# A change to a kernel

A Trainium2 kernel in raw Bass. Each change is traced through the code before it is run; then its result is given, and at the end why.

## The inputs

From the reference program:

~~~python
D_MODEL = 2048
BATCH = 1
SEQ = 256
DEPTH = 1
DEC_BATCH = 8
DEC_SEQ = 8
PAST_LEN = 2048
PAGE_SIZE = 128
MIX_WIDTH = D_MODEL
LRU_WIDTH = MIX_WIDTH // 2
LRU_HEADS = 8
LRU_BLOCK = LRU_WIDTH // LRU_HEADS
CONV_W = 4
LRU_C = 8.0
ATTN_WIDTH = MIX_WIDTH - LRU_WIDTH
HEAD_DIM = 128
N_HEADS = ATTN_WIDTH // HEAD_DIM
N_KV_HEADS = 2
GROUP = N_HEADS // N_KV_HEADS
WINDOW = 128
ROPE_THETA = 10000.0
D_FF = 5504
N_MOD = 9
EPS = 1e-6
NEG = -1e30
IN_SPLITS = (LRU_WIDTH, 2 * LRU_WIDTH, 2 * LRU_WIDTH + N_HEADS * HEAD_DIM,
             2 * LRU_WIDTH + (N_HEADS + N_KV_HEADS) * HEAD_DIM)
IN_COLS = 2 * LRU_WIDTH + (N_HEADS + 2 * N_KV_HEADS) * HEAD_DIM
kernel_name = 'hymba_rglru_swa_macaron_step'
_drawn_inputs = setup_inputs
def setup_inputs(seed: int = 0) -> dict:
    key = jax.random.key(seed)
    ks = iter(jax.random.split(key, 40))
    f32 = jnp.float32
    L = DEPTH
    def nrm(shape, scale):
        return jax.random.normal(next(ks), shape, f32) * scale
    u = jax.random.uniform(next(ks), (L, LRU_WIDTH), f32, 0.9, 0.999)
    return {
        'x_prompt': nrm((BATCH, SEQ, D_MODEL), 1.0),
        'x_sample': nrm((DEC_BATCH, DEC_SEQ, D_MODEL), 1.0),
        'c_prompt': nrm((BATCH, D_MODEL), 1.0),
        'c_sample': nrm((DEC_BATCH, D_MODEL), 1.0),
        'state_conv': nrm((L, DEC_BATCH, CONV_W - 1, LRU_WIDTH), 1.0),
        'state_lru': nrm((L, DEC_BATCH, LRU_WIDTH), 0.5),
        'cache_k_win': nrm((L, DEC_BATCH, WINDOW, N_KV_HEADS, HEAD_DIM), 1.0),
        'cache_v_win': nrm((L, DEC_BATCH, WINDOW, N_KV_HEADS, HEAD_DIM), 1.0),
        'ada_w': nrm((L, D_MODEL, N_MOD * D_MODEL), 0.5 * D_MODEL ** -0.5),
        'ada_b': nrm((L, N_MOD * D_MODEL), 0.02),
        'norm_ffn1': 1.0 + nrm((L, D_MODEL), 0.05),
        'norm_mix': 1.0 + nrm((L, D_MODEL), 0.05),
        'norm_ffn2': 1.0 + nrm((L, D_MODEL), 0.05),
        'ffn1_w_gate': nrm((L, D_MODEL, D_FF), D_MODEL ** -0.5),
        'ffn1_w_up': nrm((L, D_MODEL, D_FF), D_MODEL ** -0.5),
        'ffn1_w_down': nrm((L, D_FF, D_MODEL), D_FF ** -0.5),
        'w_in': nrm((L, D_MODEL, IN_COLS), D_MODEL ** -0.5),
        'conv_w': nrm((L, CONV_W, LRU_WIDTH), CONV_W ** -0.5),
        'conv_b': nrm((L, LRU_WIDTH), 0.02),
        'lru_w_a': nrm((L, LRU_HEADS, LRU_BLOCK, LRU_BLOCK), LRU_BLOCK ** -0.5),
        'lru_b_a': nrm((L, LRU_HEADS, LRU_BLOCK), 0.02),
        'lru_w_x': nrm((L, LRU_HEADS, LRU_BLOCK, LRU_BLOCK), LRU_BLOCK ** -0.5),
        'lru_b_x': nrm((L, LRU_HEADS, LRU_BLOCK), 0.02),
        'lru_lambda': jnp.log(u) - jnp.log1p(-u),
        'attn_sinks': nrm((L, N_HEADS), 1.0),
        'w_out': nrm((L, MIX_WIDTH, D_MODEL), MIX_WIDTH ** -0.5),
        'ffn2_w_gate': nrm((L, D_MODEL, D_FF), D_MODEL ** -0.5),
        'ffn2_w_up': nrm((L, D_MODEL, D_FF), D_MODEL ** -0.5),
        'ffn2_w_down': nrm((L, D_FF, D_MODEL), D_FF ** -0.5),
        'norm_final': 1.0 + nrm((D_MODEL,), 0.05),
    }
def setup_inputs(seed=0):
    import zlib
    import numpy as np
    out = dict(_drawn_inputs(seed))
    spreads = {}
    factors = {'norm_ffn1': 7.835, 'norm_ffn2': 7.506, 'lru_b_a': 8.0, 'lru_b_x': 8.0, 'attn_sinks': 8.0}
    for name, (base, spread) in spreads.items():
        noise = np.random.default_rng([zlib.crc32(name.encode()), seed]).standard_normal(out[name].shape)
        drawn = base * np.exp(spread * noise) if base else spread * noise
        out[name] = __import__('jax').numpy.asarray(drawn.astype(out[name].dtype))
    for name, factor in factors.items():
        out[name] = (out[name] * factor).astype(out[name].dtype)
    return out
~~~

## The kernel

This version passes the check below. Parts that the changes do not touch are left out, as marked.

~~~python
from contextlib import ExitStack
import concourse.bass as bass
from concourse import mybir
ALU = mybir.AluOpType
ACT = mybir.ActivationFunctionType
AX = mybir.AxisListType
F32 = mybir.dt.float32
F32R = mybir.dt.float32r
P = 128
D = 2048
KB = D // P
SEQ = 256
NB = 8
DS = 8
SAMP = NB * DS
T = SEQ + SAMP
NC_ = NB + 1
D_FF = 5504
FB = D_FF // P
CB = 8
# ... lines 21 to 23 left out
LH = LRU // P
CONV = 4
NH = 8
NKV = 2
GRP = NH // NKV
WIN = 128
N_MOD = 9
# ... lines 31 to 35 left out
MODS = 8
SPLIT = 4
UNIT = 1024
# ... lines 39 to 42 left out
PASSES, E = 8, 2
# ... lines 44 to 71 left out
def mixer_plan():
    order = [(24 + kv, "k", kv, 0) for kv in range(NKV)] + [(26 + kv, "v", kv, 0) for kv in range(NKV)]
    for kv in range(NKV):
        order += [(16 + GRP * kv + h, "q", kv, h) for h in range(GRP)]
        for h in range(GRP):
            order += [(GRP * kv + h, "x", kv, h), (LH + GRP * kv + h, "y", kv, h)]
    groups, gates, freed, by = [], {}, [], {"V": G_MIX, "A": 0}
    for _, kind, kv, h in order:
# ... lines 80 to 83 left out
        for _ in range(3 if of_head is not None else 1):
            who = "A" if kind in "xy" else "V"
            by[who] += 1
            freed.append((who, by[who]))
    return [o[0] for o in order], [o[1:] for o in order], groups, gates, freed
# ... lines 89 to 94 left out
def tail_plan():
    order = [(0, 1, 2) if q % 2 == 0 else (1, 0, 2) for q in range(4)]
    places, by, done = {}, {"A": 0, "V": 0}, {}
    for q in range(4):
        for i, t in enumerate(order[q]):
            who = "A" if (3 * q + i) % 2 == 0 else "V"
            by[who] += 1
            done[q, t] = (who, by[who])
            places[q, t] = (4, 5, 6, 0, 1, 2, 3)[(3 * q + i) % 7]
    return order, places, done
Y_ORDER, Y_BANK, Y_DONE = tail_plan()
TOK_DMAS = 2 + 2 * NB
C_NORM, C_CW, C_CB, C_BA, C_BX, C_LAM, C_ADAB = 0, 64, 96, 104, 112, 120, 128
C_SCONV = C_ADAB + N_MOD * KB
C_SLRU = C_SCONV + NB * 3 * LH
N_PRM = C_SLRU + NB * LH
# ... lines 111 to 118 stand in the diff
        ('k_sample', (1, NB, WIN, NKV, P)), ('v_sample', (1, NB, WIN, NKV, P))]
def build(nc, io):
    ctx = ExitStack()
    with ctx:
        def sb(name, shape, dt=F32):
            return ctx.enter_context(nc.sbuf_tensor(name, shape, dt))
        def sem(name):
            return ctx.enter_context(nc.semaphore(name))
        raw = sb("raw", [P, RAW, UNIT])
        mod_raw = sb("mod_raw", [P, MODS // 2, UNIT])
        hi = sb("hi", [P, SPLIT, UNIT], F32R)
        lo = sb("lo", [P, SPLIT, UNIT], F32R)
        x = sb("x", [P, KB, T])
        with nc.sbuf_tensor("h_hi", [P, KB, T], F32R) as h_hi, nc.sbuf_tensor("h_lo", [P, KB, T], F32R) as h_lo:
            pass
        h_free = sb("h_free", [P, 2 * KB * T])
        mod = sb("mod", [P, N_MOD * KB, NC_])
        prm = sb("prm", [P, N_PRM])
# ... lines 137 to 157 left out
        h_samp, at = carve(at, KB, SAMP)
# ... lines 159 to 162 left out
        diag, _ = carve(at, 3, P)
        sq, at = carve(at, 2, T)
        mod_raw_2, ffn_end = carve(at, MODS // 2, UNIT)
        part, _ = carve(0, 2, CB, T)
        prods = (prod, xn[:, 0:2, :], silu_g, prod)
        x_tok, _ = carve(0, 3, D)
        x_first = sq[:, 0:E, 0:SEQ]
        c_tok, _ = carve(3 * D, D)
        y_tok, _ = carve(0, 3, D)
# ... lines 172 to 174 left out
        ck_t, at = carve(at, NB, P)
        q_p, at = carve(at, GRP, SEQ)
        q_s, at = carve(at, NB, GRP, DS)
# ... lines 178 to 181 left out
        v_t, _ = carve(at, NKV, T)
        xb_p, at = carve(at, 3 + SEQ)
        xb_s, at = carve(at, NB, 3 + DS)
# ... lines 185 to 191 left out
        a_s, at = carve(at, NB, 1 + DS)
        u_p, at = carve(at, SEQ)
        u_s, at = carve(at, NB, 1 + DS)
        hs_p, at = carve(at, SEQ)
        hs_s, at = carve(at, NB, 1 + DS)
        st, at = carve(at, 288)
        at = early = max(at, ffn_end)
        tables, at = carve(at, 2 * 3 * P + 4 + 2 * T)
        ck_tok, at = carve(at, NB, P)
        cv_tok, at = carve(at, NB, P)
# ... lines 202 to 206 left out
        mod_raw_3, _ = carve(early, MODS // 2, UNIT)
        st_rows = mod_raw_2[:, 0, 0:3 * P]
        mask_p = tables[:, 0:3 * P]
        mask_s = [tables[:, 3 * P + (P + SAMP) * b:3 * P + (P + SAMP) * (b + 1)] for b in range(2)]
        group_of = tables[:, 6 * P:6 * P + 4]
        cos = tables[:, 6 * P + 4:6 * P + 4 + T]
        sin = tables[:, 6 * P + 4 + T:6 * P + 4 + 2 * T]
# ... lines 214 to 226 left out
        sink_pick = small[:, 74:78]
        eps = small[:, 78:79]
        warm = small[:, 79:80]
        final_norm = small[:, 80:96]
        rstd_tok, ms_tok = sp_e[:, 0:3], sp_q[:, 0:3]
        psum = ctx.enter_context(nc.psum_tensor("ps", [P, 8, 512], F32))
        acc = [psum[:, b, 0:T] for b in range(ACC)]
        B_MOD, B_MODT, B_NORM = 4, 6, 7
        B_SCORE, B_PT, B_TOK, B_O = 4, 5, 6, 7
        B_LAST = ACC - 1
        landed = [sem(f"landed{i}") for i in range(RAW)]
        mod_landed = [sem(f"mod_landed{i}") for i in range(MODS)]
        spare_landed = [sem(f"spare_landed{i}") for i in range(2)]
        mod_used = sem("mod_used")
        hi_done = sem("hi_done")
        lo_done = sem("lo_done")
# ... lines 243 to 249 stand in the diff
        prod_ready = sem("prod_ready")
        c_silu, c_turned, c_ready = map(sem, ("c_silu", "c_turned", "c_ready"))
        x_turned, x_moved = sem("x_turned"), sem("x_moved")
        first_squares, first_rms, first_root, diag_ready, root_spread = map(
            sem, ("first_squares", "first_rms", "first_root", "diag_ready", "root_spread"))
        all_scaled, pair_done, pool_prod = sem("all_scaled"), sem("pair_done"), sem("pool_prod")
        blank, first_scaled = sem("blank"), sem("first_scaled")
        mod_row_ready = sem("mod_row_ready")
        mod_turned = sem("mod_turned")
        mod_half = sem("mod_half")
        mod_done = sem("mod_done")
        x_done = sem("x_done")
        squared = sem("squared")
        summed = sem("summed")
        ms_ready, rms_ready, rstd_ready = sem("ms_ready"), sem("rms_ready"), sem("rstd_ready")
        samp_scaled = sem("samp_scaled")
        scale_ready = sem("scale_ready")
        xn_ready, h_hi_ready, h_ready = map(sem, ("xn_ready", "h_hi_ready", "h_ready"))
        samp_ready, samp_hi_ready, samp_lo_ready = map(sem, ("samp_ready", "samp_hi_ready", "samp_lo_ready"))
        silu_ready, a_hi_ready, a_ready = map(sem, ("silu_ready", "a_hi_ready", "a_ready"))
        swapped_ready, rope_done, tok_turned, tok_ready, tok_stored = map(
            sem, ("swapped_ready", "rope_done", "tok_turned", "tok_ready", "tok_stored"))
        ck_turned, ck_ready = sem("ck_turned"), sem("ck_ready")
        scored, masked, maxed, exp_done, probs_ready, pt_turned, pt_copied, o_ready, o_copied = map(
            sem, ("scored", "masked", "maxed", "exp_done", "probs_ready", "pt_turned", "pt_copied", "o_ready", "o_copied"))
        xc_ready, gates_ready, gate_acts, gel_z, gel_t, lru_done, state_saved = map(
# ... lines 276 to 280 left out
        xg_ready, y_turned, y_copied, y_copied_2 = sem("xg_ready"), sem("y_turned"), sem("y_copied"), sem("y_copied_2")
# ... lines 282 to 285 left out
        stored = sem("stored")
# ... lines 287 to 308 left out
        def bank(g):
            return acc[g % ACC]
        def sample(v):
            return v[:, SEQ:T].rearrange("p (b s) -> p b s", s=DS)
        def sample_part(n, k):
            if n == 0:
                return (k // E + 1, k + E) if k % E == 0 else None
            starts = (0, 1, Q, 2 * Q, 3 * Q)
            if k not in starts:
                return None
            i = starts.index(k)
            return PASSES + len(starts) * (n - 1) + i + 1, (starts + (KB,))[i + 1]
        def unit_floats(u):
            for first in (U_F1, U_F2):
                at = first + 4 * CH_U + TAIL * 4
                if at <= u < at + KB // 2:
# ... lines 325 to 334 stand in the diff
            def load(u, turns, name, unit, floats=UNIT):
                if u >= RAW or turns is not None:
                    sp.wait_ge(lo_done, plus(u - RAW + 1, turns, RAW))
                sp.dma_start(raw_slot(u)[:, 0:floats], io[name][bass.ds(unit * P, P), :]).then_inc(landed[u % RAW], 16)
            ada = io['ada_units']
            def mod_load(n, place, group):
                if isinstance(group, int) and group == 33:
                    sp.wait_ge(mod_used, 31 * MODS + n + 1)
                elif not isinstance(group, int) or group > 0:
                    sp.wait_ge(mod_used, group * MODS + (n + 1 - MODS))
                sp.dma_start(mod_slot(n, group), ada[bass.ds(place * (MODS * P) + n * P, P), :]).then_inc(mod_landed[n], 16)
            def spare_load(n, group):
                row = (group * MODS + n) * P
                sp.dma_start(spare_slot(n, group), ada[row:row + P, :]).then_inc(spare_landed[group == 35], 16)
            def ffn(u0, layer, with_mod):
                gate, up, down, down_tail = (f"ffn{layer}_{part}_units" for part in ("gate", "up", "down", "tail"))
# ... lines 351 to 367 left out
                def chunk(u, turns, c, group, mod_up, mod_down):
                    with sp.Fori(0, 4) as i:
                        up_pair(u, turns + i * 2, c * CB + i * 2, group + i if mod_up else None)
                    u += CB * 4
                    with sp.Fori(0, 2) as i:
# ... lines 373 to 382 left out
                if with_mod:
                    with sp.Fori(1, 4) as c:
# ... lines 385 to 388 left out
                    with sp.Fori(2, 4) as i:
# ... lines 390 to 392 left out
                    sp.wait_ge(unit_done, u)
# ... lines 394 to 396 left out
                else:
# ... lines 398 to 400 left out
                    with sp.Fori(1, 4) as i:
                        up_pair(u0, i * 2, i * 2, None)
                    with sp.Fori(0, 2) as i:
                        down_eight(u0 + CB * 4, i * 2, 0, i * CB, None)
                    with sp.Fori(1, 4) as c:
# ... lines 406 to 408 left out
                for n in parts:
                    mod_load(n, group, group)
            def head_unit(u):
                if u < PASSES * 4:
                    e, i = u // 4, u % 4
                    load(u, None, ('ffn1_gate_units', 'ffn1_up_units')[i % 2], 2 * e + i // 2)
                else:
                    n = u - PASSES * 4
                    load(u, None, 'ffn1_down_units', n)
            sp.dma_start(ident[:, :], io['identity']).then_inc(ident_in, 16)
            for t in range(2):
                sp.dma_start(x_tok[:, t, :], io['x_prompt'][0, t * P:(t + 1) * P, :]).then_inc(x_in[t], 16)
            sp.dma_start(x_tok[0:SAMP, 2, :], io['x_sample'].rearrange("b s n -> (b s) n")).then_inc(x_in[2], 16)
            head_group(0, range(MODS))
            for u in range(3):
                head_unit(u)
# ... lines 425 to 430 stand in the diff
                head_group(e + 1, range(6, MODS))
                for u in range(4 * e + 4, 4 * e + 7):
                    head_unit(u)
            for u in range(PASSES * 4 + 3, PASSES * 4 + KB):
                n = u - PASSES * 4
                head_unit(u)
                if n % 4 == 0:
                    head_group(8 + n // 4, range(MODS))
            head_group(12, range(MODS))
            ffn(U_F1, 1, True)
            for unit in range(8):
                load(U_MIX + unit, None, 'in_units', unit)
            for n in range(4, MIX_BLOCKS):
                for half in range(2):
                    load(U_MIX + 2 * n + half, None, 'in_units', 2 * n + half)
                if n == 6:
                    for part in range(MODS // 2):
                        mod_load(part, 34, 34)
                if n == 12:
                    sp.wait_ge(tok_ready, NKV)
                    sp.dma_start(io['v_prompt'][0, 0], tok[:, 1]).then_inc(tok_stored, 16)
                    sp.dma_start(io['k_prompt'][0, 0], tok[:, 3]).then_inc(tok_stored, 16)
                    for b in range(NB):
                        rows = slice(b * DS, (b + 1) * DS)
                        sp.dma_start(io['v_sample'][0, b, WIN - DS:], tok[rows, 2]).then_inc(tok_stored, 16)
                        sp.dma_start(io['k_sample'][0, b, WIN - DS:], tok[rows, 4]).then_inc(tok_stored, 16)
            for i in range(4):
                for unit in range(8 * i, 8 * (i + 1)):
                    load(U_OUT + unit, None, 'out_units', unit)
                if i == 2:
                    sp.wait_ge(masked, 12)
                    sp.wait_ge(o_ready, 12)
                    sp.wait_ge(gates_ready, LH)
                    for part in range(MODS // 2, MODS):
                        mod_load(part, 34, 34)
            sp.wait_ge(h_ready, 3 * KB)
            sp.wait_ge(state_saved, LH)
            for part in range(MODS):
                spare_load(part, 35)
            ffn(U_F2, 2, False)
            for q in range(4):
                cols = slice(4 * q * P, 4 * (q + 1) * P)
                for t in Y_ORDER[q]:
                    who, count = Y_DONE[q, t]
                    if q == 3 and who == "A":
                        continue
                    sp.wait_ge(y_copied if who == "A" else y_copied_2, count)
                    sp.dma_start(y_rows(q, t), y_tok[0:P if t < 2 else SAMP, t, cols]).then_inc(stored, 16)
            sp.wait_ge(stored, 12 * 16)
            sp.wait_ge(tok_stored, TOK_DMAS * 16)
            sp.wait_ge(cache_stored, 2 * 16)
            sp.wait_ge(state_stored, 5 * 16)
        @block.tensor
        def _(pe):
            mm = nc.tensor.matmul
            def turn(out, in_, n):
                return nc.tensor.transpose(out, in_, ident[0:n, 0:n])
            def arrive(u, turns):
                pe.wait_ge(lo_done, plus(u + 1, turns, RAW))
            def free_bank(g, gturns, freed_before=0):
                if g - ACC - freed_before >= 0 or gturns is not None:
                    pe.wait_ge(dve_freed, plus(g - ACC + 1 - freed_before, gturns, ACC))
            def products(out, u, j, cols, col, r_hi, r_lo, first, last):
                w_hi = hi_slot(u)[:, j * cols + col:j * cols + col + P]
                w_lo = lo_slot(u)[:, j * cols + col:j * cols + col + P]
# ... lines 496 to 498 left out
            def mod_unit(part, group):
# ... lines 500 to 507 left out
                for j in range(2):
                    for h in range(2):
                        rows = slice(32 * (2 * j + h), 32 * (2 * j + h + 1))
# ... lines 511 to 520 left out
            def warm_up(b, times):
                for _ in range(times):
# ... lines 523 to 530 left out
            def turn_x(t, b):
                per, width = (4, P) if t < 2 else (8, SAMP)
# ... lines 533 to 561 left out
            pe.wait_ge(ident_in, 16)
# ... lines 563 to 581 left out
            def pass_unit(e, i):
# ... lines 583 to 585 left out
                if u == 0:
                    pe.wait_ge(x_moved, X_MOVES)
                    pe.wait_ge(samp_lo_ready, 1)
                    order = [(j, m) for j in range(E) for m in range(4)]
                else:
                    order = [(j, m) for m in range(4) for j in range(E)]
                for n, (j, m) in enumerate(order):
# ... lines 593 to 766 left out
            def token_major(kv):
# ... lines 768 to 776 left out
                turn(psum[0:SAMP, B_TOK, 3 * P:4 * P], v_t[:, kv, SEQ:T], P)
                turn(psum[0:SAMP, B_O, 0:P], k_t[:, kv, SEQ:T], P).then_inc(tok_turned, 1)
# ... lines 779 to 788 left out
            def scores(kv, t):
# ... lines 790 to 799 left out
                else:
# ... lines 801 to 804 left out
                    last = mm(out[:, P:P + SAMP], q_s[:, b0:b0 + 4, :, :].rearrange("p b g s -> p (b g s)"),
                              k_t[:, kv, SEQ:T], start=True, stop=True)
                last.then_inc(scored, 1)
            def turn_probs(kv, t):
# ... lines 809 to 818 left out
                else:
                    turn(out[:, 0:P], score[:, 0:P], P)
                    last = turn(out[0:SAMP, P:2 * P], score[:, P:P + SAMP], P)
                last.then_inc(pt_turned, 1)
            def values(kv, t):
# ... lines 824 to 834 left out
                else:
                    if t == GRP:
                        pe.wait_ge(cv_in, 16 * (kv + 1))
                    mm(out[:, 0:P], tok[0:SAMP, 2, kv, :], probs_t[0:SAMP, P:2 * P], start=True, stop=False)
# ... lines 839 to 908 left out
            def turn_y(q):
                for i, t in enumerate(Y_ORDER[q]):
                    n = 3 * q + i
                    rows = P if t < 2 else SAMP
# ... lines 913 to 917 left out
                    if n >= 7:
                        who, count = Y_DONE[(n - 7) // 3, Y_ORDER[(n - 7) // 3][(n - 7) % 3]]
                        pe.wait_ge(y_copied if who == "A" else y_copied_2, count)
# ... lines 921 to 925 left out
            def token_sums(src, b):
                for t in range(3):
                    rows = P if t < 2 else SAMP
# ... lines 929 to 937 left out
                turn_y(q)
        @block.scalar
        def _(act):
            run = nc.scalar.activation
            chained = [0]
            def chain(instruction):
                chained[0] += 1
                instruction.then_inc(act_chain, 1)
                act.wait_ge(act_chain, chained[0])
            def split(u, turns=None):
                n = unit_floats(u)
                act.wait_ge(landed[u % RAW], plus(16 * (u // RAW + 1), turns, 16))
                run(hi_slot(u)[:, 0:n], raw_slot(u)[:, 0:n], ACT.Copy).then_inc(hi_done, 1)
            def finished(u, turns=None):
                act.wait_ge(unit_done, plus(u + 1, turns, RAW))
            def copy_mod():
# ... lines 954 to 959 stand in the diff
                act.wait_ge(ready, count)
                if (n - 1) * KB + m >= 2:
                    act.wait_ge(summed, SUMMED[n] + m - 1)
                run(sq[:, m % 2, :], x[:, m, :], ACT.Square).then_inc(squared, 1)
            def root_table():
                run(warm, eps, ACT.Sqrt)
            def rms(n):
                act.wait_ge(ms_ready, n)
                run(rms_t, psum[:, B_NORM, 0:T], ACT.Sqrt, bias=eps, scale=1.0 / D).then_inc(rms_ready, 1)
            def modulate(n, sh, first, end, u=None):
                for k in range(first, end):
                    if u is not None and k in EARLY:
                        finished(u + EARLY.index(k))
                        split(u + EARLY.index(k) + SPLIT)
                    act.wait_ge(xn_ready, n * KB + k + 1)
                    run(h_hi[:, k, 0:SEQ], xn[:, k % 3, 0:SEQ], ACT.Identity,
# ... lines 976 to 994 left out
            run(rstd_tok, ms_tok, ACT.Sqrt, bias=eps, scale=1.0 / D).then_inc(first_rms, 1)
# ... lines 996 to 1138 left out
            def evacuate(n):
# ... lines 1140 to 1148 left out
                if kind == "x":
# ... lines 1150 to 1152 left out
                    run(xb_s[:, :, 3:3 + DS], sample(src), ACT.Copy).then_inc(act_freed, 1)
# ... lines 1154 to 1165 left out
            def gate_functions(kv, h):
# ... lines 1167 to 1170 left out
                chain(run(a_s[:, :, 1:1 + DS], sample(th_r), ACT.Exp, scale=m4, bias=m4))
# ... lines 1172 to 1180 left out
            def copy_probs(kv, t):
# ... lines 1182 to 1184 left out
                else:
                    run(probs_t[:, 0:P], psum[:, B_PT, 0:P], ACT.Copy)
                    run(probs_t[0:SAMP, P:2 * P], psum[0:SAMP, B_PT, P:2 * P], ACT.Copy).then_inc(pt_copied, 1)
            def copy_values(kv, t):
# ... lines 1189 to 1191 left out
                else:
                    for g in range(GRP):
                        src = psum[:, B_O, 0:P].rearrange("p (b g s) -> p g b s", g=GRP, s=DS)[:, g]
                        dst = mix[:, LH + GRP * kv + g, SEQ + 32 * (t - GRP):SEQ + 32 * (t - GRP + 1)]
                        last = run(dst.rearrange("p (b s) -> p b s", s=DS), src, ACT.Copy)
                    last.then_inc(o_copied, 1)
            def exponents(kv, t):
# ... lines 1199 to 1204 left out
                else:
                    run(score[:, 0:P + SAMP], score[:, 0:P + SAMP], ACT.Exp, bias=neg_top[:, 0:1], accum_out=den[:, 0:1])
# ... lines 1207 to 1292 left out
            copy_group(35)
            act.wait_ge(st_turned, 1)
            run(st_rows[:, 0:2 * P], psum[:, B_PT, 0:2 * P], ACT.Copy)
            run(st_rows[0:32, 2 * P:3 * P], psum[0:32, B_PT, 2 * P:3 * P], ACT.Copy).then_inc(st_copied, 1)
            ffn(U_F2, G_F2, X_F2, 3, False)
            act.wait_ge(tok_part, 2)
            act.wait_ge(tok_ms, 2)
            for t in range(3):
                rows = P if t < 2 else SAMP
                last = run(rstd_tok[0:rows, t:t + 1], psum[0:rows, B_LAST, t:t + 1], ACT.Sqrt, bias=ms_tok[0:rows, t:t + 1],
                           scale=1.0 / D)
            last.then_inc(tok_rms, 1)
            act.wait_ge(tok_rstd, 1)
            for q in range(4):
                for i, t in enumerate(Y_ORDER[q]):
                    if Y_DONE[q, t][0] == "A":
                        act.wait_ge(y_turned, 3 * q + i + 1)
# ... lines 1310 to 1316 stand in the diff
        def _(dve):
            v = nc.vector
            chained = [0]
            def chain(instruction):
                chained[0] += 1
                instruction.then_inc(dve_chain, 1)
                dve.wait_ge(dve_chain, chained[0])
            def split(u, turns=None):
                n = unit_floats(u)
                dve.wait_ge(hi_done, plus(u + 1, turns, RAW))
                v.tensor_tensor(lo_slot(u)[:, 0:n], raw_slot(u)[:, 0:n], hi_slot(u)[:, 0:n],
                                ALU.subtract).then_inc(lo_done, 1)
            def finished(u, turns=None):
                dve.wait_ge(unit_done, plus(u + 1, turns, RAW))
            def add_mod(group):
                at = mod[:, bass.ds(group * 4, 4), :].rearrange("p (h c) n -> p h c n", c=2)
                bias = prm[:, bass.ds(group * 4 + C_ADAB, 4)].rearrange("p (h c) -> p h c", c=2)
                add_sums(group, at, bias)
            def add_pairs(group):
                blk = slice(E * group, E * (group + 1))
                at = mod[:, 0:2 * KB, :].rearrange("p (h k) n -> p h k n", h=2)[:, :, blk, :]
                bias = prm[:, C_ADAB:C_ADAB + 2 * KB].rearrange("p (h k) -> p h k", h=2)[:, :, blk]
# ... lines 1339 to 1346 left out
            v.memset(x_tok[SAMP:P, 2, :], 0.0).then_inc(blank, 1)
# ... lines 1348 to 1352 left out
            def scale(n, vector, k0, blocks, groups):
                at = mod[:, KB * vector + k0:KB * vector + k0 + blocks, :]
                w = prm[:, C_NORM + KB * n + k0:C_NORM + KB * n + k0 + blocks].unsqueeze(2).broadcast_to((P, blocks, NC_))
# ... lines 1356 to 1375 left out
            def samples(n, sh, k):
# ... lines 1377 to 1379 left out
                out = part_q.rearrange("p k (b s) -> p k b s", s=DS)
                dve.wait_ge(samp_scaled, (n - 1) * 4 + k // Q + 1)
                chain(v.tensor_tensor(part_q, part_q, rstd[:, SEQ:T].unsqueeze(1).broadcast_to((P, blocks, SAMP)), ALU.mult))
                v.tensor_tensor(out, out, mod[:, KB * sh + k:KB * sh + end_k, 1:NC_].unsqueeze(3).broadcast_to((P, blocks, NB, DS)),
# ... lines 1384 to 1404 left out
            def lru_constants():
                lam = prm[:, C_LAM:C_LAM + LH]
# ... lines 1407 to 1421 left out
                v.tensor_scalar(half_ba, prm[:, C_BA:C_BA + LH], 0.5, None, ALU.mult)
                v.tensor_scalar(half_bx, prm[:, C_BX:C_BX + LH], 0.5, None, ALU.mult)
                v.tensor_copy(final_norm, prm[:, C_NORM + 3 * KB:C_NORM + 4 * KB])
            def move_x(t, b):
                per, width = (4, P) if t < 2 else (8, SAMP)
# ... lines 1427 to 1444 left out
            v.tensor_tensor(h_samp[:, 0:E, :], x[:, 0:E, SEQ:T], rstd[:, SEQ:T].unsqueeze(1).broadcast_to((P, E, SAMP)),
# ... lines 1446 to 1449 left out
            dve.wait_ge(prm_in, 16)
# ... lines 1451 to 1466 left out
            def take_pair(e, i, pair):
# ... lines 1468 to 1470 left out
                blk = slice(i // 2 * 4 + 2 * pair, i // 2 * 4 + 2 * pair + 2)
# ... lines 1472 to 1481 left out
            def multiply_pair(n):
                blk = slice(2 * n, 2 * n + 2)
# ... lines 1484 to 1486 left out
            def rest_of_pair(n):
                blk = slice(2 * n, 2 * n + 2)
# ... lines 1489 to 1530 left out
            def update(m, g, vector, before):
# ... lines 1532 to 1536 left out
                v.tensor_tensor(sample(prod[:, g % 2, :]), sample(src), gate[:, 1:NC_].unsqueeze(2).broadcast_to((P, NB, DS)),
# ... lines 1538 to 1661 left out
            conv_state = prm[:, C_SCONV:C_SCONV + NB * 3 * LH].rearrange("p (b j k) -> p b j k", j=3, k=LH)
            new_conv_s = st[:, 0:192].rearrange("p (b j k) -> p b j k", j=3, k=LH)
            new_conv_p = st[:, 256:280].rearrange("p (j k) -> p j k", k=LH)
            def first_tap(head):
# ... lines 1666 to 1671 left out
                w = [prm[:, C_CW + j * LH + head:C_CW + j * LH + head + 1] for j in range(CONV)]
                b = prm[:, C_CB + head:C_CB + head + 1]
                v.tensor_copy(new_conv_s[:, :, :, head], xb_s[:, :, DS:DS + 3])
                v.tensor_copy(new_conv_p[:, :, head], xb_p[:, SEQ:SEQ + 3])
                v.tensor_scalar(xc[:, 0:SEQ], xb_p[:, 0:SEQ], w[0], b, ALU.mult, ALU.add)
                chain(v.tensor_scalar(sample(xc), xb_s[:, :, 0:DS], w[0], b, ALU.mult, ALU.add))
            def other_taps(head):
                xc = xc2[:, head % 2, :]
                w = [prm[:, C_CW + j * LH + head:C_CW + j * LH + head + 1] for j in range(CONV)]
                for j in range(1, CONV):
                    v.scalar_tensor_tensor(out=xc[:, 0:SEQ], in0=xb_p[:, j:j + SEQ], scalar=w[j], in1=xc[:, 0:SEQ],
                                           op0=ALU.mult, op1=ALU.add)
                    last = v.scalar_tensor_tensor(out=sample(xc), in0=xb_s[:, :, j:j + DS], scalar=w[j], in1=sample(xc),
# ... lines 1685 to 1688 left out
            def recurrence(head):
                dve.wait_ge(gate_acts, head + 1)
                v.scalar_tensor_tensor(out=root[:, 0:SEQ], in0=a_p, scalar=1.0, in1=root[:, 0:SEQ], op0=ALU.add, op1=ALU.mult)
                chain(v.scalar_tensor_tensor(out=sample(root), in0=a_s[:, :, 1:1 + DS], scalar=1.0, in1=sample(root),
# ... lines 1693 to 1697 left out
                v.tensor_copy(u_s[:, :, 0], prm[:, C_SLRU:C_SLRU + NB * LH].rearrange("p (b k) -> p b k", k=LH)[:, :, head])
                chain(v.tensor_tensor(u_s[:, :, 1:1 + DS], sample(root), sample(xc), ALU.mult))
# ... lines 1700 to 1707 left out
                v.scalar_tensor_tensor(out=sample(mix[:, head, :]), in0=sample(gel), scalar=0.5, in1=hs_s[:, :, 1:1 + DS],
                                       op0=ALU.mult, op1=ALU.mult).then_inc(lru_done, 1)
            def copy_tokens(kv):
# ... lines 1711 to 1715 left out
                v.tensor_copy(tok[0:SAMP, 2, kv, :], src[0:SAMP, 3 * P:4 * P])
                v.tensor_copy(tok[0:SAMP, 4, kv, :], psum[0:SAMP, B_O, 0:P]).then_inc(tok_ready, 1)
            def softmax_head(kv, t):
                job = 6 * kv + t
                dve.wait_ge(scored, job + 1)
                n, mask = (3 * P, mask_p) if t < GRP else (P + SAMP, mask_s[t - GRP])
# ... lines 1722 to 1733 left out
            def softmax_tail(kv, t):
# ... lines 1735 to 1742 left out
                else:
                    v.tensor_scalar(score[:, 0:P + SAMP], score[:, 0:P + SAMP], den[:, 0:1], None,
# ... lines 1745 to 1754 left out
                    first_tap(GRP * kv + h)
                if attends:
                    softmax_tail(kv, t)
                if kind == "x":
                    other_taps(GRP * kv + h)
            def pick_sinks():
                dve.wait_ge(sinks_in, 16)
                for kv in range(NKV):
                    chain(v.tensor_tensor(sink_pick, sinks[:, GRP * kv:GRP * (kv + 1)], group_of, ALU.mult))
                    chain(v.reduce_sum(sink_s[:, kv:kv + 1], sink_pick, AX.X))
            def operand(first, end):
                for k in range(first, end):
                    if k < LH - 1:
                        dve.wait_ge(early_hi, k + 1)
                    else:
                        dve.wait_ge(h_hi_ready, 2 * KB + (k + LH) % KB + 1)
# ... lines 1771 to 1776 stand in the diff
                    evacuate(0)
                if m == 7:
                    evacuate(2)
                    evacuate(3)
                split(U_MIX + m + SPLIT)
                if m == 6:
                    evacuate(1)
            add_mod(33)
            pick_sinks()
            for n in range(4, MIX_BLOCKS):
                last = n == MIX_BLOCKS - 1
                finished(U_MIX + 2 * n)
                if not last:
                    split(U_MIX + 2 * n + SPLIT)
                finished(U_MIX + 2 * n + 1)
                evacuate(n)
# ... lines 1793 to 1824 left out
            v.tensor_scalar(ms_tok[:, 0:2], psum[:, B_NORM, 0:2], 1.0 / D, EPS, ALU.mult, ALU.add).then_inc(tok_part, 1)
            v.tensor_scalar(ms_tok[0:SAMP, 2:3], psum[0:SAMP, B_NORM, 2:3], 1.0 / D, EPS, ALU.mult, ALU.add).then_inc(tok_part, 1)
            dve.wait_ge(tok_rms, 1)
            v.reciprocal(rstd_tok[:, 0:2], rstd_tok[:, 0:2])
            v.reciprocal(rstd_tok[0:SAMP, 2:3], rstd_tok[0:SAMP, 2:3]).then_inc(tok_rstd, 1)
            dve.wait_ge(tok_rstd, 1)
            for q in range(4):
                for i, t in enumerate(Y_ORDER[q]):
                    if Y_DONE[q, t][0] == "V":
                        dve.wait_ge(y_turned, 3 * q + i + 1)
                        rows = P if t < 2 else SAMP
                        v.tensor_scalar(y_tok[0:rows, t, 4 * q * P:4 * (q + 1) * P], psum[0:rows, Y_BANK[q, t], :],
                                        rstd_tok[0:rows, t:t + 1], None, ALU.mult).then_inc(y_copied_2, 1)
        @block.gpsimd
        def _(pool):
            g = nc.gpsimd
            chained = [0]
            def chain(instruction):
                chained[0] += 1
                instruction.then_inc(pool_chain, 1)
# ... lines 1845 to 1851 stand in the diff
            def load_cached_values(kv):
                src = io['cache_v_win'][0, :, :, kv, :].rearrange("b s d -> s b d")
                pool.dma_start(cv_tok, src).then_inc(cv_in, 16)
            def load_gates(kv):
                heads = slice(GRP * kv, GRP * (kv + 1))
                pool.dma_start(w_a, io['lru_w_a'][0, heads].rearrange("h i j -> i h j")).then_inc(gates_in, 16)
                pool.dma_start(w_x, io['lru_w_x'][0, heads].rearrange("h i j -> i h j")).then_inc(gates_in, 16)
            def add_squares(n, end, sc=None):
                for m in range(end):
                    pool.wait_ge(squared, (n - 1) * KB + m + 1)
                    if m == 0:
                        if n > 1:
                            pool.wait_ge(ms_ready, n - 1)
                        g.tensor_copy(sum_sq, sq[:, 0, :]).then_inc(summed, 1)
                    else:
                        pool.wait_ge(summed, SUMMED[n] + m)
                        g.tensor_tensor(sum_sq, sum_sq, sq[:, m % 2, :], ALU.add).then_inc(summed, 1)
                    if sc is not None and m % Q == Q - 1:
                        scaled_samples(sc, m // Q).then_inc(samp_scaled, 1)
            def vec(at, k):
                return mod[:, KB * at + k:KB * at + k + Q, 1:NC_].unsqueeze(3).broadcast_to((P, Q, NB, DS))
            def scaled_samples(sc, q):
                k = q * Q
                out = h_samp[:, k:k + Q, :].rearrange("p k (b s) -> p k b s", s=DS)
                return g.tensor_tensor(out, x[:, k:k + Q, SEQ:T].rearrange("p k (b s) -> p k b s", s=DS), vec(sc, k), ALU.mult)
            def scale_samples():
                pool.wait_ge(rstd_ready, 1)
                pool.wait_ge(x_moved, X_MOVES)
                g.tensor_tensor(h_samp[:, E:KB, :], x[:, E:KB, SEQ:T],
                                rstd[:, SEQ:T].unsqueeze(1).broadcast_to((P, KB - E, SAMP)), ALU.mult).then_inc(all_scaled, 1)
                pool.wait_ge(all_scaled, 1)
                pool.wait_ge(prm_in, 16)
            def samples(sc, sh):
                for e in range(PASSES):
                    pool.wait_ge(scale_ready, e + 1)
                    k = e * E
                    out = h_samp[:, k:k + E, :].rearrange("p k (b s) -> p k b s", s=DS)
                    vectors = [mod[:, KB * at + k:KB * at + k + E, 1:NC_].unsqueeze(3).broadcast_to((P, E, NB, DS))
                               for at in (sc, sh)]
                    chain(g.tensor_tensor(out, out, vectors[0], ALU.mult))
                    g.tensor_tensor(out, out, vectors[1], ALU.add).then_inc(samp_ready, 1)
            def squares_and_samples(n, sc):
                pool.wait_ge(scale_ready, PASSES + n)
                add_squares(n, KB - 1, sc)
                pool.wait_ge(squared, (n - 1) * KB + KB)
                scaled_samples(sc, Q - 1).then_inc(samp_scaled, 1)
            scale_samples()
            samples(1, 0)
            for n in range(2):
                pool.wait_ge(silu_ready, 2 * n + 2)
# ... lines 1902 to 1907 stand in the diff
            pool.wait_ge(mod_used, 16 * MODS)
            load_cached_keys(0)
            pool.wait_ge(mod_used, 18 * MODS)
            load_cached_values(0)
            pool.wait_ge(mod_used, 20 * MODS)
            load_gates(0)
            for n, (new, old) in enumerate((('k_sample', 'cache_k_win'), ('v_sample', 'cache_v_win'))):
                pool.wait_ge(mod_used, (22 + 2 * n) * MODS)
                pool.dma_start(io[new][0, :, 0:WIN - DS].rearrange("b s h d -> b (s h d)"),
                               io[old][0, :, DS:WIN].rearrange("b s h d -> b (s h d)")).then_inc(cache_stored, 16)
            squares_and_samples(1, 4)
            conv_state = prm[:, C_SCONV:C_SCONV + NB * 3 * LH].rearrange("p (b j k) -> p b j k", j=3, k=LH)
            new_lru_s = st[:, 192:256].rearrange("p (b k) -> p b k", k=LH)
            new_lru_p = st[:, 280:288]
            def old_state(head):
                if head == 0:
# ... lines 1924 to 1929 left out
            def save_state(head):
                pool.wait_ge(lru_done, head + 1)
                g.tensor_copy(new_lru_s[:, :, head], hs_s[:, :, DS])
# ... lines 1933 to 1955 left out
            conv_rows = io['conv_sample'][0].rearrange("b j (k n) -> (b j k) n", n=P)
            pool.dma_start(conv_rows[0:P], st_rows[:, 0:P]).then_inc(state_stored, 16)
            pool.dma_start(conv_rows[P:192], st_rows[0:64, P:2 * P]).then_inc(state_stored, 16)
            pool.dma_start(io['lru_sample'][0].rearrange("b (k n) -> (b k) n", n=P), st_rows[64:P, P:2 * P]).then_inc(state_stored, 16)
            pool.dma_start(io['conv_prompt'][0, 0].rearrange("j (k n) -> (j k) n", n=P), st_rows[0:24, 2 * P:3 * P]).then_inc(state_stored, 16)
            pool.dma_start(io['lru_prompt'][0].rearrange("a (k n) -> (a k) n", n=P), st_rows[24:32, 2 * P:3 * P]).then_inc(state_stored, 16)
            add_squares(3, KB - 1)
def shape_constants(np):
    i, j = np.arange(P)[:, None], np.arange(2 * P)[None, :]
    never = np.float32(-1e30)
    t = np.zeros((P, 6 * P + 4 + 2 * T), np.float32)
    t[:, 0:P] = np.where(j[:, :P] <= i, 0, never)
    t[:, P:3 * P] = np.where((j <= P + i) & (j >= i), 0, never)
    step, seq = i % DS, i // (GRP * DS)
    new = np.arange(SAMP)[None, :]
    for half in range(2):
        m = t[:, 3 * P + (P + SAMP) * half:3 * P + (P + SAMP) * (half + 1)]
        m[:, 0:P] = np.where(j[:, :P] >= step, 0, never)
        m[:, P:] = np.where((new // DS == 4 * half + seq) & (new % DS <= step), 0, never)
    t[:, 6 * P:6 * P + 4] = (i // DS % GRP == np.arange(GRP)[None, :])
    pos = np.concatenate([np.arange(SEQ), np.tile(PAST + np.arange(DS), NB)]).astype(np.float32)
    inv = (np.float32(10000.0) ** (-np.arange(64, dtype=np.float32) / np.float32(64))).astype(np.float32)
    ang = inv[:, None] * pos[None, :]
    c, s = np.cos(ang), np.sin(ang)
    t[:, 6 * P + 4:6 * P + 4 + T] = np.concatenate([c, c])
    t[:, 6 * P + 4 + T:] = np.concatenate([-s, s])
    return {'identity': np.eye(P, dtype=np.float32), 'tables': t}
def weight_units(np, inputs):
    def units(pieces):
        return np.concatenate([p.reshape(P, -1) for p in pieces])
    def cut(w, k0, k1, c0, c1):
        return w.reshape(-1, P, w.shape[1])[k0:k1, :, c0:c1].transpose(1, 0, 2)
# ... lines 1988 to 1991 left out
    w = {name: np.asarray(inputs[name])[0] for name in ('ada_w', 'ffn1_w_gate', 'ffn1_w_up', 'ffn1_w_down', 'w_in', 'w_out',
                                                        'ffn2_w_gate', 'ffn2_w_up', 'ffn2_w_down')}
    pairs = w['ada_w'][:, 0:2 * D].reshape(D, 2, PASSES, E * P).transpose(0, 2, 1, 3).reshape(D, 2 * D)
    ada = np.concatenate([pairs, w['ada_w'][:, 2 * D:]], axis=1)
    laid = {'ada_units': ada.reshape(MODS, 2, P, -1, 512).transpose(3, 0, 2, 1, 4).reshape(-1, UNIT)}
    for layer in (1, 2):
        for part in ('gate', 'up'):
            m = w[f'ffn{layer}_w_{part}']
            if layer == 1:
                first, begin = [cut(m, e * E, (e + 1) * E, i * 4 * P, (i + 1) * 4 * P) for e in range(PASSES) for i in range(2)], CB
            else:
                first, begin = quarters(m, 0), 2
            laid[f'ffn{layer}_{part}_units'] = units(first + [u for block in range(begin, FB) for u in halves(m, block)])
        m = w[f'ffn{layer}_w_down']
        laid[f'ffn{layer}_down_units'] = units([cut(m, c * CB, (c + 1) * CB, n * P, (n + 1) * P)
                                                for c in range(CHUNKS) for n in range(KB)])
        laid[f'ffn{layer}_tail_units'] = units([cut(m, CHUNKS * CB, FB, 2 * n * P, 2 * (n + 1) * P) for n in range(KB // 2)])
    first = [u for both in zip(*(quarters(w['w_in'], MIX_ORDER[2 * i]) for i in range(2))) for u in both]
    laid['in_units'] = units(first + [u for block in MIX_ORDER[4:] for u in halves(w['w_in'], block)])
    laid['out_units'] = units([halves(w['w_out'], 4 * i + m)[1 - half] for i in range(4) for half in range(2) for m in range(4)])
# ... lines 2012 to 2019 stand in the diff
    from concourse.bass_utils import run_bass_kernel_spmd
    nc = bacc.Bacc("TRN2", target_bir_lowering=False, num_devices=1)
    data = {**inputs, **weight_units(np, inputs), **parameters(np, inputs), **shape_constants(np)}
    arrays, io = {}, {}
    for name in INS:
        a = np.ascontiguousarray(data[name])
        arrays[f"in_{name}"] = a
        io[name] = nc.dram_tensor(f"in_{name}", a.shape, mybir.dt.from_np(a.dtype), kind="ExternalInput").ap()
    for name, shape in OUTS:
# ... lines 2029 to 2032 stand in the diff
~~~

## The check

Each version is built for the chip and then run in the instruction-level simulator with its race detector on. The run must end, and the outputs must be finite and agree with the reference within bounds. A version can fail by a data race, a semaphore race, a deadlock, NaN or inf, wrong values, a read of memory that it has not written, or a refusal by the build. The simulator fills memory that was never written with NaN and refuses most reads of bytes that still belong to an earlier tile.

## Change 1, to the kernel above

~~~diff
--- before.py
+++ after.py
@@ -111,8 +111,8 @@
 INS = ['x_prompt', 'x_sample', 'c_prompt', 'c_sample', 'cache_k_win', 'cache_v_win', 'ada_units',
        'ffn1_gate_units', 'ffn1_up_units', 'ffn1_down_units', 'ffn1_tail_units', 'in_units', 'lru_w_a',
        'lru_w_x', 'attn_sinks', 'out_units', 'ffn2_gate_units', 'ffn2_up_units', 'ffn2_down_units',
-       'ffn2_tail_units', 'params', 'identity', 'tables']
-OUTS = [('y_prompt', (1, SEQ, D)), ('y_sample', (NB, DS, D)),
+       'ffn2_tail_units', 'params', 'states', 'identity', 'tables']
+OUTS = [('y_prompt_units', (4 * SEQ, 4 * P)), ('y_sample_units', (4 * SAMP, 4 * P)),
         ('conv_prompt', (1, 1, 3, LRU)), ('lru_prompt', (1, 1, LRU)),
         ('k_prompt', (1, 1, WIN, NKV, P)), ('v_prompt', (1, 1, WIN, NKV, P)),
         ('conv_sample', (1, NB, 3, LRU)), ('lru_sample', (1, NB, LRU)),
@@ -243,7 +243,7 @@
         unit_done = sem("unit_done")
         dve_freed = sem("dve_freed")
         act_freed = sem("act_freed")
-        c_in, prm_in, ident_in, tables_in = map(sem, ("c_in", "prm_in", "ident_in", "tables_in"))
+        c_in, prm_in, states_in, ident_in, tables_in = map(sem, ("c_in", "prm_in", "states_in", "ident_in", "tables_in"))
         x_in = [sem(f"x_in{t}") for t in range(3)]
         ck_in, cv_in, gates_in, sinks_in = map(sem, ("ck_in", "cv_in", "gates_in", "sinks_in"))
         set_up = sem("set_up")
@@ -325,10 +325,10 @@
                     return TU
             return UNIT
         def y_rows(q, t):
-            cols = slice(4 * q * P, 4 * (q + 1) * P)
             if t < 2:
-                return io['y_prompt'][0, t * P:(t + 1) * P, cols]
-            return io['y_sample'].rearrange("b s n -> (b s) n")[:, cols]
+                row = (2 * q + t) * P
+                return io['y_prompt_units'][row:row + P, :]
+            return io['y_sample_units'][q * SAMP:(q + 1) * SAMP, :]
         block = ctx.enter_context(nc.Block())
         @block.sync
         def _(sp):
@@ -425,6 +425,7 @@
             head_group(1, range(MODS))
             for u in range(3, 7):
                 head_unit(u)
+            sp.dma_start(prm[:, C_SCONV:N_PRM], io['states']).then_inc(states_in, 16)
             for e in range(1, PASSES):
                 head_group(e + 1, range(6))
                 head_unit(4 * e + 3)
@@ -954,6 +955,7 @@
                 run(mod_row, psum[:, B_MOD, 0:256], ACT.Copy).then_inc(mod_row_ready, 1)
             act.dma_start(c_tok[0:1, :], io['c_prompt']).then_inc(c_in, 16)
             act.dma_start(c_tok[1:NC_, :], io['c_sample']).then_inc(c_in, 16)
+            act.dma_start(prm[:, 0:C_SCONV], io['params']).then_inc(prm_in, 16)
             act.wait_ge(c_in, 32)
             run(c_tok[0:NC_, :], c_tok[0:NC_, :], ACT.Silu).then_inc(c_silu, 1)
             def square(m, n, ready, count):
@@ -1310,7 +1312,7 @@
                         rows = P if t < 2 else SAMP
                         run(y_tok[0:rows, t, 4 * q * P:4 * (q + 1) * P], psum[0:rows, Y_BANK[q, t], :], ACT.Copy,
                             scale=rstd_tok[0:rows, t:t + 1]).then_inc(y_copied, 1)
-                        if q == 3:
+                        if q >= 2:
                             act.wait_ge(y_copied, Y_DONE[q, t][1])
                             act.dma_start(y_rows(q, t), y_tok[0:rows, t, 4 * q * P:4 * (q + 1) * P]).then_inc(stored, 16)
         @block.vector
@@ -1771,6 +1773,7 @@
                     slot = (k + LH) % KB
                     v.tensor_tensor(h_lo[:, slot, :], mix[:, k, :], h_hi[:, slot, :], ALU.subtract).then_inc(h_ready, 1)
             dve.wait_ge(tables_in, 16)
+            dve.wait_ge(states_in, 16)
             for m in range(len(EARLY), 8):
                 finished(U_MIX + m)
                 if m == 6:
@@ -1845,7 +1848,6 @@
                 pool.wait_ge(pool_chain, chained[0])
             g.memset(ones, 1.0).then_inc(set_up, 1)
             g.memset(eps, EPS).then_inc(set_up, 1)
-            pool.dma_start(prm[:, :], io['params']).then_inc(prm_in, 16)
             def load_cached_keys(kv):
                 src = io['cache_k_win'][0, :, :, kv, :].rearrange("b s d -> s b d")
                 pool.dma_start(ck_tok, src).then_inc(ck_in, 16)
@@ -1902,6 +1904,7 @@
                 pool.wait_ge(dve_freed, G_F1 + 4 * (4 * (PASSES - 1) + 1) + 2 * n + 2)
                 g.tensor_tensor(prods[n], part[:, 0, 2 * n:2 * n + 2, :], part[:, 1, 2 * n:2 * n + 2, :],
                                 ALU.mult).then_inc(pool_prod, 1)
+            pool.wait_ge(states_in, 16)
             pool.wait_ge(mod_used, 14 * MODS)
             pool.dma_start(sinks, io['attn_sinks'].broadcast_to((P, NH))).then_inc(sinks_in, 16)
             pool.dma_start(tables, io['tables']).then_inc(tables_in, 16)
@@ -2012,8 +2015,10 @@
     return laid
 def parameters(np, inputs):
     order = ('norm_ffn1', 'norm_mix', 'norm_ffn2', 'norm_final', 'conv_w', 'conv_b', 'lru_b_a', 'lru_b_x', 'lru_lambda',
-             'ada_b', 'state_conv', 'state_lru')
-    return {'params': np.concatenate([np.asarray(inputs[name]).reshape(-1, P).T for name in order], axis=1)}
+             'ada_b')
+    states = ('state_conv', 'state_lru')
+    return {key: np.concatenate([np.asarray(inputs[name]).reshape(-1, P).T for name in names], axis=1)
+            for key, names in (('params', order), ('states', states))}
 def kernel(**inputs):
     import numpy as np
     import concourse.bacc as bacc
@@ -2029,4 +2034,7 @@
         io[name] = nc.dram_tensor(f"out_{name}", shape, F32, kind="ExternalOutput").ap()
     build(nc, io)
     r = run_bass_kernel_spmd(nc, [arrays], core_ids=[0])
-    return tuple(r.results[0][f"out_{name}"] for name, _ in OUTS)
+    out = {name: np.asarray(r.results[0][f"out_{name}"]) for name, _ in OUTS}
+    out['y_prompt_units'] = out['y_prompt_units'].reshape(4, SEQ, 4 * P).transpose(1, 0, 2).reshape(1, SEQ, D)
+    out['y_sample_units'] = out['y_sample_units'].reshape(4, SAMP, 4 * P).transpose(1, 0, 2).reshape(NB, DS, D)
+    return tuple(out[name] for name, _ in OUTS)
~~~

### Trace

1. The diff, hunk by hunk.
 - INS/OUTS: new input `states`; `y_prompt_units` (4·256, 512) and `y_sample_units` (4·64, 512) replace the y outputs.
 - Semaphores: adds `states_in`.
 - `y_rows`: returns contiguous row blocks of the new outputs.
 - SP: new DMA into `prm[:, C_SCONV:N_PRM]`, incrementing `states_in` by 16, placed after `head_unit(6)`.
 - ACT: `prm[:, 0:C_SCONV]` from `params`, incrementing `prm_in` by 16.
 - ACT tail: `q == 3` becomes `q >= 2` for its own stores, which increment `stored`.
 - DVE: waits `states_in` before the mixer blocks.
 - Pool: loses the whole `prm` DMA and gains a wait on `states_in`.
 - `parameters`: returns two arrays.
 - `kernel`: reassembles y on the host.

2. Do the two parameter arrays fit their columns? C_ADAB is 128 and N_MOD·KB is 144, so C_SCONV is 272. LH is 1024/128 = 8, so NB·3·LH = 192 gives C_SLRU = 464, and 64 more gives N_PRM = 528.
 `params`: four norms take 64 columns, `conv_w` 32 (96), `conv_b` 8 (104), `lru_b_a` 8 (112), `lru_b_x` 8 (120), `lru_lambda` 8 (128), `ada_b` 144 (272). This matches `prm[:, 0:C_SCONV]`.
 `states`: 8·3·1024/128 = 192 plus 8·1024/128 = 64, which is 256 = 528 − 272. Order and places are those of the old single array. The destinations are disjoint column ranges of the tensor `prm`, which is allocated by `sb` and is not a carve of `h_free`.

3. Is each half of `prm` written before its readers? The lower half has 16 on `prm_in`, one DMA only. DVE has `dve.wait_ge(prm_in, 16)` and Pool has `pool.wait_ge(prm_in, 16)` in `scale_samples`. Both values still mean the full transfer, and the Trainium skill's DMA page says that only the full 16 shows that all data has landed.
 The upper half is read on DVE by `recurrence` (`prm[:, C_SLRU:...]`). It belongs to the mixer blocks, and `dve.wait_ge(states_in, 16)` stands before `for m in range(len(EARLY), 8)`, where `evacuate(0)` first occurs. Pool reads its own `conv_state` in or after `old_state`, below `pool.wait_ge(states_in, 16)`. Some bodies (1666 to 1671, 1924 to 1929) are left out; their printed call sites or definitions lie after these waits.

4. Could the moved DMAs hang anything? The ACT DMA is issued before `act.wait_ge(c_in, 32)` and has no wait of its own. `c_in` still receives only its two DMAs, so 32 is still their total. Removing Pool's DMA removes no wait.
 The SP DMA follows loads that SP had to issue anyway, and SP itself gains no wait. Pool's new wait comes after two `pool_prod` products of FFN 1; the states DMA is issued before passes 1 to 7 are even loaded, so it does not depend on Pool passing this point. No cycle appears. A [128, 256] fp32 copy gives 128 rows of 1 KiB, far from the descriptor limit.

5. Is the new y layout right? For q = 0, t = 0 the row is 0; for q = 2, t = 1 it is (4+1)·128 = 640; for q = 3, t = 1 it is 896, ending at 1024. Host: `reshape(4, 256, 512).transpose(1, 0, 2).reshape(1, 256, 2048)` puts block q in columns 512q to 512q+511, as before. Samples: q·64 to (q+1)·64, ending at 256; `(4, 64, 512)` turned gives `(64, 2048)`, then (8, 8, 2048). The source slices `y_tok[rows, t, cols]` are 512 wide. Values and bounds agree, and distinct (q, t) pairs touch distinct rows.

6. Who stores each block? `tail_plan` gives "A" when 3q+i is even, so n = 0, 2, 4, 6, 8, 10 are ACT tiles with counts 1 to 6. The others belong to V.
 q = 0: n = 0 and 2 are A. SP stores them after `y_copied` ≥ 1 and ≥ 2; ACT issues no DMA.
 q = 2: the order is (0, 1, 2), with n = 6 (t = 0, count 4) and n = 8 (t = 2, count 5) on A. ACT now passes `if q >= 2:`, waits `y_copied` ≥ 4, and issues `act.dma_start(y_rows(2, 0), ...)`. Does SP skip that tile? Its loop has `if q == 3 and who == "A": continue`, and no hunk touches that line. With q = 2 the condition is false. SP therefore waits `y_copied` ≥ 4 and issues `sp.dma_start(y_rows(2, 0), ...)` as well.
 q = 3: n = 10 is A; SP skips it and ACT stores it, once.

7. Are the two stores of one block ordered? Both write rows 512 to 639 of `y_prompt_units` for n = 6, and rows 128 to 191 of `y_sample_units` for n = 8. Each issuer waits only on `y_copied`, which is the producer's event and says nothing about the other DMA. Neither waits on `stored` between them. The DMA page states that nothing orders DMAs across the 16 engines and that the completion semaphore is the ordering available. These are two unordered writes to the same DRAM bytes on every schedule. Both read the same `y_tok` slice, so the values would agree; the conflict is in the accesses.

8. The count of `stored`: SP issues 12 − 1 = 11 stores, since q = 3 holds n = 9, 10, 11 and only 10 is A. ACT issues n = 6, 8 and 10, which is 3. The total is 14·16 = 224, while SP waits for `12 * 16` = 192. That wait can be met by different sets of increments, with up to two DMAs still in flight. This is a second fault, on a semaphore, and is reached only after the duplicate stores have been issued.

9. Other new operands: the ACT and SP DMAs use fp32 on both sides with no cast and no transpose, which their queues allow. ACT's own wait on `y_copied` for n = 6 uses its own count 4, incremented by the instruction just before, so it does not block. One more semaphore joins a list of single names plus small arrays; the exact total depends on left-out lines.

10. Weighing: the parameter split and the y layout hold up. The tail gives ACT the stores of q = 2 without taking them from SP. The duplicate DRAM writes of n = 6 come first and are certain; the over-counted `stored` wait follows at the end. The forecast is a data race on the y outputs, with the semaphore race as the nearest alternative.

Verdict before the run: it fails with a data race (chance of passing: 4 in 100).

### Result

The version failed with a data race.

~~~text
RaceCondition: Single-core race (core 0)
WRITE(out_y_prompt_units) without proper synchronization with prior op WRITE(out_y_prompt_units) that updates stored to 96, but this WRITE only waited on stored >= 0. Both are SDMA packets (numbered per (queue, engine) ring, over the whole run, in the order their producers registered them): prior is packets on HWDGE queue of Activation (qActDynamicHW) engines 0,1,2,3,4,5,6,7,8,9,10,11,12,13,14,15 (#3 on engine 0); current is packets on HWDGE queue of SP (qSPDynamicHW) engines 0,1,2,3,4,5,6,7,8,9,10,11,12,13,14,15 (#925 on engine 0): different DMA queues, and nothing but a waited semaphore orde [cut]
Prior Instruction I-13928 : ACT DMACopy wait:S[y_copied]>=4 out=[dt.float32@out_y_prompt_units_set+262144:[[512, 128], [1, 512]]] in=[dt.float32@work_set+1024:[[18500, 128], [1, 512]]] queue=qActDynamicHW mode=Copy oob_is_err=True cce_op=AluOpType.bypass single_packet=False ant_dge_precooked=True  update:S[stored]+=16
Current Instruction I-1816 :  SP DMACopy wait:S[y_copied]>=4 out=[dt.float32@out_y_prompt_units_set+262144:[[512, 128], [1, 512]]] in=[dt.float32@work_set+1024:[[18500, 128], [1, 512]]] queue=qSPDynamicHW mode=Copy oob_is_err=True cce_op=AluOpType.bypass single_packet=False ant_dge_precooked=True  update:S[stored]+=16
~~~

## Trying a fix

Steps 6 and 7 found it. Offset 262144 is row 512 of `y_prompt_units`, tile n = 6; both stores wait only `y_copied` >= 4, and 96 is the ACT store's `stored` value. SP must skip exactly the tiles ACT stores, which also restores step 8's total.

~~~diff
--- before.py
+++ after.py
@@ -474,5 +474,5 @@
                 for t in Y_ORDER[q]:
                     who, count = Y_DONE[q, t]
-                    if q == 3 and who == "A":
+                    if q >= 2 and who == "A":
                         continue
                     sp.wait_ge(y_copied if who == "A" else y_copied_2, count)
~~~

SP now skips n = 6, 8 and 10, and ACT stores exactly those, so every block has one writer. Nine SP stores and three ACT stores give 12 · 16 = 192, the value the final wait expects. The patch adds no wait. What remains is a fault the race hid, likely in the split parameter loads or their left-out readers; the printed order of waits makes that unlikely. Chance of passing: 93 in 100.

The patched version passed the check.

The pass bears out the cause and the check reports no fault in the patched version; it was a simulator run, not one on a chip. The patch cures the fault: each block has one issuer, no wait is added, and the change keeps the ACT stores for q = 2. The one line also brings the total of `stored` down from the 224 of step 8 to the 192 of the final wait; the try's "restores step 8's total" should have named 192. The parameter split and the y layout passed only together with it.

## Why change 1 failed

The deciding rule is that of the Trainium skill's DMA page: neither a shared engine nor a shared queue orders the writes of two DMAs, nothing orders DMAs across engines, and a waited completion semaphore is the ordering available. The reported stores ran on two queues, with no such wait between them. Before the change, `q == 3` stood in both SP's skip and ACT's store, so each tile had one issuer.

On a chip the reported pair would write equal bytes from the same unchanged `y_tok` slice, so that pair alone should leave right values (not run). The failing version's 14 stores against a wait for 192 are a different matter: the wait can pass with data still outstanding. Whether output would be lost at the kernel's end is not settled.

The trace in hindsight. The forecast of a data race on the y outputs was right. Steps 6 and 7 decided it, and both hold.

Step 8 says "with up to two DMAs still in flight". 14·16 − 192 = 32 increments may be missing, and since each engine posts its own, they can be spread over more than two DMAs. Step 8 also says that the second fault "is reached only after the duplicate stores have been issued". SP reaches the final wait after its own 11 stores, and no printed wait makes ACT's store of n = 8 be issued by then. The patched version does not have this second fault.

Step 4 says the states DMA is issued "before passes 1 to 7 are even loaded". `for u in range(3, 7)` has already issued units 4, 5 and 6, which belong to pass 1. The absence of a cycle does not hang on it.

Step 9 says that ACT's wait on `y_copied` for n = 6 "does not block". The increment is attached to the copy and fires when the copy completes, so the wait does hold ACT until then; it only cannot deadlock.

Step 3 rested partly on left-out bodies. It says that "their printed call sites or definitions lie after these waits". That holds for `old_state`, but `first_tap` is both defined and called above `dve.wait_ge(states_in, 16)` in the print, inside a function whose head is left out; the place in the text does not show when that call runs. The patched version keeps those lines and passed in the simulator.

To carry over. When a change moves some DMA stores from one issuing engine to another, compare the two conditions tile by tile, so that each tile has one issuer, or a waited completion semaphore between its two stores, and recount the increments against the final wait.
